# A change to a kernel

A Trainium2 kernel in raw Bass. Each change is traced through the code before it is run; then its result is given, and at the end why.

## The inputs

From the reference program:

~~~python
D_MODEL = 1024
BATCH = 1
SEQ = 1024
DEPTH = 1
HEAD_DIM = 64
HEADS_PER_GROUP = 4
DILATION_GROUPS = ((128, 1), (512, 4), (2048, 16))
N_GROUPS = len(DILATION_GROUPS)
ATTN_WIDTH = N_GROUPS * HEADS_PER_GROUP * HEAD_DIM
ATTN_OUT = HEADS_PER_GROUP * HEAD_DIM
ROPE_THETA = 500000.0
ROPE_DIM = HEAD_DIM // 4
NEG_BIG = -1e30
HYENA_WIDTH = D_MODEL // 2
HYENA_ORDER = 2
HYENA_EMB = 33
HYENA_BANDS = (HYENA_EMB - 1) // 2
HYENA_FILTER_HIDDEN = 64
HYENA_SHORT = 3
HYENA_DECAY_SHORT_PCT = 0.3
HYENA_DECAY_LONG_PCT = 1.5
HYENA_DECAY_TARGET = 1e-2
HYENA_FILTER_INIT = 0.05
PEER_HEADS = 8
PEER_NKEYS = 128
PEER_EXPERTS = PEER_NKEYS * PEER_NKEYS
PEER_KEY_DIM = 128
PEER_TOPK = 16
PEER_CHUNK = 128
N_BRANCH = 2
IN_WIDTH = (HYENA_ORDER + 1) * HYENA_WIDTH + 3 * ATTN_WIDTH + N_BRANCH * D_MODEL
DN_ALPHA = (2.0 * DEPTH) ** 0.25
DN_BETA = (8.0 * DEPTH) ** -0.25
ADA_INIT = 0.2
LN_EPS = 1e-5
kernel_name = 'hybrid_hyena_dilated_attn_peer_encoder'
def setup_inputs(seed: int = 0) -> dict:
    key = jax.random.key(seed)
    ks = jax.random.split(key, 32)
    f32 = jnp.float32
    def nrm(k, shape, scale):
        return jax.random.normal(k, shape, f32) * scale
    L, D, HW, HFH = DEPTH, D_MODEL, HYENA_WIDTH, HYENA_FILTER_HIDDEN
    return {
        'x': nrm(ks[0], (BATCH, SEQ, D), 1.0),
        'c': nrm(ks[1], (BATCH, D), 1.0),
        'positions': jnp.broadcast_to(jnp.arange(SEQ, dtype=jnp.int32)[None, :], (BATCH, SEQ)),
        'w_ada': nrm(ks[2], (L, D, 6 * D), ADA_INIT * D ** -0.5),
        'b_ada': nrm(ks[3], (L, 6 * D), 0.02),
        'w_in': nrm(ks[4], (L, D, IN_WIDTH), D ** -0.5),
        'hy_conv_w': nrm(ks[5], (L, HYENA_SHORT, 3 * HW), HYENA_SHORT ** -0.5),
        'hy_conv_b': nrm(ks[6], (L, 3 * HW), 0.02),
        'hy_f1_w': nrm(ks[7], (L, HYENA_EMB, HFH), HYENA_EMB ** -0.5),
        'hy_f1_b': nrm(ks[8], (L, HFH), 0.1),
        'hy_f1_freq': 1.0 + nrm(ks[9], (L, HFH), 0.01),
        'hy_f2_w': nrm(ks[10], (L, HFH, HFH), HFH ** -0.5),
        'hy_f2_b': nrm(ks[11], (L, HFH), 0.1),
        'hy_f2_freq': 1.0 + nrm(ks[12], (L, HFH), 0.01),
        'hy_f3_w': nrm(ks[13], (L, HFH, 2 * HYENA_ORDER * HW), HYENA_FILTER_INIT * HFH ** -0.5),
        'hy_bias': nrm(ks[14], (L, HYENA_ORDER, HW), 1.0),
        'w_branch_hyena': nrm(ks[15], (L, HW, D), HW ** -0.5),
        'w_branch_attn': nrm(ks[16], (L, ATTN_OUT, D), ATTN_OUT ** -0.5),
        'w_out': nrm(ks[17], (L, D, D), DN_BETA * D ** -0.5),
        'ln1_g': 1.0 + nrm(ks[18], (L, D), 0.01),
        'ln1_b': nrm(ks[19], (L, D), 0.01),
        'peer_wq': nrm(ks[20], (L, D, PEER_HEADS * 2 * PEER_KEY_DIM), D ** -0.5),
        'peer_keys': nrm(ks[21], (L, PEER_HEADS, 2, PEER_NKEYS, PEER_KEY_DIM), PEER_KEY_DIM ** -0.5),
        'peer_u': nrm(ks[22], (L, PEER_EXPERTS, D), D ** -0.5),
        'peer_v': nrm(ks[23], (L, PEER_EXPERTS, D), DN_BETA),
        'ln2_g': 1.0 + nrm(ks[24], (L, D), 0.01),
        'ln2_b': nrm(ks[25], (L, D), 0.01),
    }
def setup_inputs(seed=0):
    import zlib
    import numpy as np
    out = dict(_drawn_inputs(seed))
    spreads = {}
    factors = {'hy_f1_freq': 7.466, 'hy_f2_freq': 7.204, 'ln2_g': 5.715, 'ln2_b': 5.61}
    for name, (base, spread) in spreads.items():
        noise = np.random.default_rng([zlib.crc32(name.encode()), seed]).standard_normal(out[name].shape)
        drawn = base * np.exp(spread * noise) if base else spread * noise
        out[name] = jnp.asarray(drawn.astype(out[name].dtype))
    for name, factor in factors.items():
        out[name] = (out[name] * factor).astype(out[name].dtype)
    return out
~~~

## The kernel

This version passes the check below. Parts that the changes do not touch are left out, as marked.

~~~python
import math
from contextlib import ExitStack
import numpy as np
import concourse.bass as bass
from concourse import mybir
F32 = mybir.dt.float32
F32R = mybir.dt.float32r
F16 = mybir.dt.float16
I32 = mybir.dt.int32
U32 = mybir.dt.uint32
ALU = mybir.AluOpType
ACT = mybir.ActivationFunctionType
AX = mybir.AxisListType.X
P = 128
SEQ = 1024
D = 1024
KT = D // P
# ... lines 18 to 20 left out
HD = 64
SLOTS = 4
ROPE = 8
PH = 8
NK = 128
TOPK = 16
# ... lines 27 to 32 left out
QC = 384
MAGIC = 1.5 * 2.0 ** 23
TWO_PI = (6.28125, 0.0019340515136718750, 1.2556659146443102e-06)
class Chain:
    def __init__(self, eng, sem):
        self.eng, self.sem, self.base, self.n = eng, sem, 0, 0
    def link(self, ins, K=None):
        self.n += 1
        ins.then_inc(self.sem, 1)
        if K is None:
            self.eng.wait_ge(self.sem, self.base + self.n)
        else:
            hold(self.eng, K, self.sem, self.base + self.n)
# ... lines 46 to 48 left out
    def done(self, times):
        assert self.n == self.per, (self.n, self.per)
        self.base, self.n = self.start + times * self.per, 0
def hold(eng, K, sem, value):
    eng.wait_ge(sem, value)
    eng.sem_inc(K["passed"], 1)
# ... lines 55 to 77 left out
        chain.link(v.scalar_tensor_tensor(out=x, in0=turns, scalar=-part, in1=x, op0=ALU.mult, op1=ALU.add))
# ... lines 79 to 83 left out
    ctx = ExitStack()
# ... lines 85 to 184 left out
def stage_spectra(nc, S, K, T):
    ctx = ExitStack()
    with ctx:
# ... lines 188 to 202 left out
        near_ok, far_ok, stored = sem("near_ok"), sem("far_ok"), sem("stored")
# ... lines 204 to 374 left out
def stage_qkv(nc, S, K, T):
    ctx = ExitStack()
    with ctx:
# ... lines 378 to 387 left out
        rows = flat[:, 0:4 * QC].rearrange("p (a b) -> p a b", b=QC)
# ... lines 389 to 395 left out
        stored = [sem(f"stored{k}") for k in range(4)]
# ... lines 397 to 440 left out
        def _(pe):
# ... lines 442 to 445 left out
            def turn(i):
                pe.wait_ge(act_q, i + 1)
                pe.wait_ge(rot, i + 1)
                if i >= 4:
                    hold(pe, K, t_out, i - 3)
                for a in range(3):
                    last = nc.tensor.transpose(tps[:, i % 4, a * P:(a + 1) * P], rows[:, i % 4, a * P:(a + 1) * P], K["ident"][:, :])
                last.then_inc(t_mm, 1)
# ... lines 454 to 606 left out
def stage_mix(nc, S, K, T):
    ctx = ExitStack()
    with ctx:
# ... lines 610 to 624 left out
        weight, both = sb("weight", [P, 32]), sb("both", [P, HD])
# ... lines 626 to 654 left out
        beside, m = [], len(lead)
# ... lines 656 to 733 left out
        def _(pe):
# ... lines 735 to 745 left out
            def scores(n):
                if n:
                    hold(pe, K, s_used, n)
                if n < NEAR:
                    t = n // 2
                    for e in range(2):
                        rows = slice(HD * e, HD * e + HD)
# ... lines 753 to 758 left out
                rows = slice(HD * (hs % 2), HD * (hs % 2) + HD)
# ... lines 760 to 765 left out
            def turn(n):
                hold(pe, K, p_ok, n + 1)
                if n:
                    hold(pe, K, t_act, n)
                    hold(pe, K, t_dve, n)
                if n % SLOTS == 2 and n > NEAR + SLOTS:
                    hold(pe, K, yt_ok, (n - NEAR) // SLOTS)
                for i in range(width(n) // P):
                    last = nc.tensor.transpose(tps[:, i // 2, i % 2 * P:(i % 2 + 1) * P], prob[:, i * P:(i + 1) * P], K["ident"][:, :])
                last.then_inc(t_mm, 1)
# ... lines 776 to 981 left out
def stage_hyena(nc, S, K, T):
    ctx = ExitStack()
    with ctx:
# ... lines 985 to 1056 left out
        def _(pe):
            def turn(o, tt):
                for c in range(4):
                    last = nc.tensor.transpose(turned(tt)[:, c * P:(c + 1) * P],
                                               parity(yh[c])[:, tt // FT, (tt % FT) * P:(tt % FT + 1) * P], K["ident"][:, :])
                last.then_inc(tp, 1)
# ... lines 1063 to 1194 left out
    ctx = ExitStack()
# ... lines 1196 to 1305 left out
    ch.link(v.scalar_tensor_tensor(out=row, in0=row, scalar=stats[:, 12:13], in1=gain, op0=ALU.subtract, op1=ALU.mult))
    return v.scalar_tensor_tensor(out=row, in0=row, scalar=stats[:, 15:16], in1=base, op0=ALU.mult, op1=ALU.add)
def stage_out(nc, S, K, T):
    ctx = ExitStack()
    with ctx:
# ... lines 1311 to 1314 left out
        ln = sb("ln", [P, 2, D])
        x, row = sb("x", [P, 2, D]), sb("row", [P, 2, D])
        stats = sb("stats", [P, 16])
# ... lines 1318 to 1320 left out
        stored = [sem(f"stored{k}") for k in range(2)]
        ln_in, m_hi, m_lo, mm, chain_s = (sem(n) for n in ("ln_in", "m_hi", "m_lo", "mm", "chain"))
        x_used, var_ok, root_ok, row_ok, turned, u_ok = (sem(n) for n in ("x_used", "var_ok", "root_ok", "row_ok", "turned", "u_ok"))
        block = ctx.enter_context(nc.Block())
        rows = lambda t, n: t.rearrange("(a p) n -> a p n", p=P)[n]
# ... lines 1326 to 1341 left out
        def _(pe):
# ... lines 1343 to 1352 left out
            def turn(n):
                s = n % 2
                pe.wait_ge(row_ok, n + 1)
                pe.wait_ge(u_ok, n + 1)
                for k in range(KT):
                    last = nc.tensor.transpose(tps[:, 2 * s + k // 4, (k % 4) * P:(k % 4 + 1) * P],
                                               row[:, s, k * P:(k + 1) * P], K["ident"][:, :])
                last.then_inc(turned, 1)
# ... lines 1361 to 1410 left out
def stage_query(nc, S, K, T):
    ctx = ExitStack()
    with ctx:
# ... lines 1414 to 1427 left out
        stored = [sem(f"stored{k}") for k in range(2)]
        keys_in, u_hi, u_lo, w_hi, w_ok, mm, q_act, q_dve, s_mm, s_act, s_dve, back_mm, back_ok = (sem(n) for n in (
            "keys_in", "u_hi", "u_lo", "w_hi", "w_ok", "mm", "q_act", "q_dve", "s_mm", "s_act", "s_dve", "back_mm", "back_ok"))
        ut, ut_h, ut_l, gelu_a = K["ut"], K["ut_h"], K["ut_l"], K["gelu_a"]
# ... lines 1432 to 1462 left out
        def _(pe):
# ... lines 1464 to 1501 left out
            def ahead(a):
# ... lines 1503 to 1514 left out
        def _(act):
# ... lines 1516 to 1549 left out
            def split(a):
                act.wait_ge(ut_in[a % 2], 16 * (a // 2 + 1))
                nc.scalar.activation(ut_h[a][:, :, :], ut[:, a % 2, :, :], ACT.Copy).then_inc(ut_hi, 1)
# ... lines 1553 to 1565 left out
            act.dma_start(S["ahead"][0], gelu_a[:, 0, :]).then_inc(K["head_stored"][0], 16)
            gelu(1)
            act.wait_ge(gelu_ok, 4)
            act.dma_start(S["ahead"][1], gelu_a[:, 1, :]).then_inc(K["head_stored"][1], 16)
            for s in range(2):
                act.wait_ge(stored[s], 16 * (HP // 2 + 1))
        @block.vector
        def _(dve):
# ... lines 1574 to 1576 left out
            for h in range(2):
                cut = slice(h * HALF, (h + 1) * HALF)
                for k in range(KT):
                    dve.wait_ge(u_hi, KT * h + k + 1)
                    v.tensor_tensor(u_l[:, k, cut], K["u2"][:, k, cut], u_h[:, k, cut].bitcast(F32), ALU.subtract).then_inc(u_lo, 1)
# ... lines 1582 to 1588 left out
            def put(s, n):
                hold(dve, K, s_mm, n + 3)
                dve.wait_ge(stored[s], 16 * (n // 2 + 1))
                v.tensor_copy(sc[:, s, EARLY:KT, :], sps[:, 2 * s + 1, :].rearrange("p (a k) -> p a k", k=NK)).then_inc(s_dve, 1)
# ... lines 1593 to 1617 left out
PICKS = PH * TOPK
AT = 7
HEAD = 2
SPLITS = 3
FIRST = HEAD + AT * KT
BESIDE = NK - FIRST
GATHERED = 2
DENSE = SEQ - GATHERED * P
DT = DENSE // P
DH = DENSE // 2
SLOTS_G = 4
# ... lines 1629 to 1641 left out
def stage_select(nc, S, K, T):
    ctx = ExitStack()
    with ctx:
        sb = lambda n, s, d=F32: ctx.enter_context(nc.sbuf_tensor("se_" + n, s, d))
        sem = lambda n: ctx.enter_context(nc.semaphore("se_" + n))
# ... lines 1647 to 1659 left out
        got = [K["big"][:, r, :] for r in (0, 1, 2, 3, 6, 7)]
# ... lines 1661 to 1664 left out
        gelu_a = K["gelu_a"]
# ... lines 1666 to 1674 left out
        act_stored = [sem(f"act_stored{k}") for k in range(2)]
# ... lines 1676 to 1689 left out
        def _(sp):
# ... lines 1691 to 1700 left out
            sp.dma_start(steps[:, :, :, :].rearrange("p a j x -> p (a j x)"), T["steps"].partition_broadcast(P)).then_inc(small, 16)
            sp.dma_start(K["iota"][:, :], T["iota"][0:NK].partition_broadcast(P)).then_inc(small, 16)
# ... lines 1703 to 1711 left out
        def _(pool):
            def low(n):
                pool.wait_ge(ut_hi, n + 1)
                nc.gpsimd.tensor_tensor(ut_l[split_of(n)][:, :, :], ut[:, n % 2, :, :], ut_h[split_of(n)][:, :, :].bitcast(F32),
                                        ALU.subtract).then_inc(ut_ok, 1)
            def fetch(q):
                if q >= SLOTS_S:
                    pool.wait_ge(dot_ok, q - SLOTS_S + 1)
                nc.gpsimd.indirect_dma_start(got[q % SLOTS_S], None, T["urows"], picked(K, q)).then_inc(got_in[q % SLOTS_S], 16)
# ... lines 1721 to 1751 left out
        def _(act):
            def split(a):
                act.wait_ge(ut_in[a % 2], 16 * (a // 2 + 1))
                if a >= SPLITS:
                    act.wait_ge(a_mm, 2 * (a - SPLITS) + 2)
                nc.scalar.activation(ut_h[split_of(a)][:, :, :], ut[:, a % 2, :, :], ACT.Copy).then_inc(ut_hi, 1)
# ... lines 1758 to 1766 left out
            for a in range(AT * KT):
# ... lines 1768 to 1770 left out
                if a >= 2:
                    act.wait_ge(act_stored[slot], 16 * (a // 2))
# ... lines 1773 to 1779 left out
                act.dma_start(S["ahead"][HEAD + a], gelu_a[:, slot, :]).then_inc(act_stored[slot], 16)
# ... lines 1781 to 1784 left out
            for s in range(2):
                act.wait_ge(act_stored[s], 16 * (AT * KT // 2))
        @block.vector
        def _(dve):
# ... lines 1789 to 1816 left out
            def tokens(n):
# ... lines 1818 to 1847 left out
                v.tensor_tensor(e[:, s, :, :], cv[:, :, :], first, ALU.subtract).then_inc(e_in, 1)
# ... lines 1849 to 1865 left out
                spread = hit[:, :, :, :].rearrange("p a j (k h) -> p (a j) k h", h=PH)
# ... lines 1867 to 1894 left out
def stage_gates(nc, S, K, T):
    ctx = ExitStack()
    with ctx:
        sb = lambda n, s, d=F32: ctx.enter_context(nc.sbuf_tensor("ga_" + n, s, d))
        sem = lambda n: ctx.enter_context(nc.semaphore("ga_" + n))
        G = 4
        TW = 48
# ... lines 1902 to 1908 left out
        more = sb("rows", [P, 2, D])
        got = [more[:, 0, :], more[:, 1, :], flat[:, NK * TW:NK * TW + D], flat[:, NK * TW + D:NK * TW + 2 * D]]
        u_h, u_l = K["u_h"], K["u_l"]
        ut, ut_h, ut_l = K["ut"], K["ut_h"], K["ut_l"]
        gelu_a = K["gelu_a"]
# ... lines 1914 to 1918 left out
        stored = [sem(f"stored{k}") for k in range(2)]
        ut_in = [sem(f"ut_in{k}") for k in range(2)]
        act_stored = [sem(f"act_stored{k}") for k in range(2)]
        got_in = [sem(f"got_in{k}") for k in range(SLOTS_G)]
# ... lines 1923 to 1928 left out
        ROWS = (GATHERED * PICKS - SOON) // TURNS
# ... lines 1930 to 1943 left out
        def _(sp):
            def load(s, n):
                sp.wait_ge(ut_ok, n + 1)
                sp.dma_start(ut[:, s, :, :], T["utab"][n + FIRST]).then_inc(ut_in[s], 16)
            for n in range(1, BESIDE):
                load(n % 2, n)
            sp.wait_ge(stored[0], 16 * PIECES * (BLOCKS // 2))
            for n in range(2):
                sp.dma_start(K["vt"][:, n, :], T["vtab"][n]).then_inc(K["vt_in"][n], 16)
                sp.dma_start(K["c"][:, n, :], S["ahead"][n]).then_inc(K["c_in"][n], 16)
            sp.wait_ge(stored[1], 16 * PIECES * (BLOCKS // 2 - 1))
# ... lines 1955 to 1958 left out
        def _(pool):
            pool.sem_inc(dot_ok, SLOTS_G)
            for q in range(ROWS * TURNS):
                pool.wait_ge(dot_ok, q + 1)
                nc.gpsimd.indirect_dma_start(got[q % SLOTS_G], None, T["urows"],
                                             picked(K, SOON + q)).then_inc(got_in[q % SLOTS_G], 16)
# ... lines 1965 to 1990 left out
        def _(act):
            act.sem_inc(act_out, 4)
            act.sem_inc(gelu_ok, 4)
            for s in range(2):
                act.sem_inc(act_stored[s], 16)
            def split(n):
                act.wait_ge(ut_in[n % 2], 16 * ((n + 1) // 2))
                if n >= SPLITS:
                    act.wait_ge(a_mm, 2 * (n - SPLITS) + 6)
                nc.scalar.activation(ut_h[split_of(n)][:, :, :], ut[:, n % 2, :, :], ACT.Copy).then_inc(ut_hi, 1)
# ... lines 2001 to 2006 left out
            def gelu(a, n, h):
                act.wait_ge(a_mm, 2 * n + h + 5)
                nc.scalar.activation(gelu_a[:, a, h * DH:(h + 1) * DH], aps[:, 2 * a + h, 0:DH], ACT.Gelu).then_inc(gelu_ok, 1)
            def store(block, lo, hi, done):
                act.dma_start(S["gates"].rearrange("i j t -> j i t")[:, lo:hi, block * TW:(block + 1) * TW],
                              wide[block % 2][:, lo:hi, :]).then_inc(done, 16)
# ... lines 2013 to 2024 left out
            for n in range(BESIDE):
                i, q, a = n // TILES, n % TILES, n % 2
                if n + 2 < BESIDE:
                    split(n + 2)
                if n == BESIDE - 1:
                    act.wait_ge(dot_ok, SLOTS_G + ROWS * TURNS)
                    nc.scalar.activation(K["dots"][:, :, :], K["dots"][:, :, :], ACT.Gelu).then_inc(coef_ok, 1)
                act.wait_ge(act_stored[a], 16 * (n // 2 + 1))
                todo = list(groups_beside(q))
# ... lines 2034 to 2037 left out
                for h in range(2):
                    gelu(a, n, h)
                    for b in (todo[:-1], todo[-1:])[h]:
                        m = GROUPS * i + b
                        if m + AHEAD < BLOCKS * BLOCK:
                            weigh(m + AHEAD)
                        if m % BLOCK == 0 and m // BLOCK >= 2:
                            hold(act, K, stored[m // BLOCK % 2], 16 * PIECES * (m // BLOCK // 2))
                        scatter_out(m)
# ... lines 2047 to 2053 stand in the diff
                    store(block, NK // PIECES * c, NK // PIECES * (c + 1), stored[block % 2])
                if BLOCKS * BLOCK - 1 in todo:
                    assert not waiting
                    act.wait_ge(act_out, BLOCKS * BLOCK + 4)
                    for c, (lo, hi) in enumerate(((0, 2), (2, 8), (8, NK))):
                        store(BLOCKS - 1, lo, hi, K["last_gates"][c])
# ... lines 2060 to 2066 stand in the diff
            ch = Chain(dve, chain_s)
            dve.sem_inc(ut_ok, 3)
            w = K["sel"][:, 2, :]
            ch.link(v.tensor_copy(iota[:, :], K["iota"][:, :]))
            ch.link(v.tensor_scalar(gs[:, 1, :], w, GATE_SCALE, None, ALU.mult))
            ch.link(v.tensor_copy(gh16[:, :], gs[:, 1, :]))
            ch.link(v.tensor_copy(gs[:, 0, :], gh16[:, :]))
            ch.link(v.tensor_tensor(gs[:, 1, :], gs[:, 1, :], gs[:, 0, :], ALU.subtract))
            v.sem_inc(shares_ok, 1)
            def one_hot(m, b):
                dve.wait_ge(mm, m + 1)
                for t in range(G):
                    at = slice(m * G + t, m * G + t + 1)
                    v.tensor_scalar(second[:, b, t, :], iota[:, :], K["sel"][:, 1, at], None, ALU.is_equal)
                    if t in BY_ACT:
                        last = v.tensor_scalar(first[:, b, 0, t, :], iota[:, :], K["sel"][:, 0, at], None, ALU.is_equal)
                        continue
# ... lines 2084 to 2087 left out
            def dot(i, j):
                k, turn = j % SLOTS_G, ROWS // SLOTS_G * i + j // SLOTS_G
                dve.wait_ge(got_in[k], 16 * (turn + 1))
# ... lines 2091 to 2094 left out
            def low(n):
                dve.wait_ge(ut_hi, n)
                v.tensor_tensor(ut_l[split_of(n)][:, :, :], ut[:, n % 2, :, :], ut_h[split_of(n)][:, :, :].bitcast(F32),
                                ALU.subtract).then_inc(ut_ok, 1)
# ... lines 2099 to 2113 left out
def stage_values(nc, S, K, T, out):
    ctx = ExitStack()
    with ctx:
        sb = lambda n, s, d=F32: ctx.enter_context(nc.sbuf_tensor("va_" + n, s, d))
        sem = lambda n: ctx.enter_context(nc.semaphore("va_" + n))
        sums = K["sums"]
        GT = 4
        NG = NK // GT
        BODY = NG - 2
        vt, wt, c = K["vt"], K["wt"], K["c"]
        vt_h, vt_l = sb("vt_h", [P, 2, GT, D], F32R), sb("vt_l", [P, 2, GT, D], F32R)
        c_h, c_l = sb("c_h", [P, 2, GT, DENSE], F32R), sb("c_l", [P, 2, GT, DENSE], F32R)
        got = sb("rows", [P, SLOTS_G, D])
# ... lines 2127 to 2133 stand in the diff
        vt_hi, vt_ok, c_ok, c_hi, c_lo, f_mm, f_ok = (sem(n) for n in ("vt_hi", "vt_ok", "c_ok", "c_hi", "c_lo", "f_mm", "f_ok"))
        group_mm, done_mm, done_ok = (sem(n) for n in ("group_mm", "done_mm", "done_ok"))
        ln_in, x1_used, var_ok, root_ok, row_ok, stored, chain_s = (sem(n) for n in (
            "ln_in", "x1_used", "var_ok", "root_ok", "row_ok", "stored", "chain"))
        stay_ok, added_ok, gain_ok, scaled_ok, last_ok = (sem(n) for n in (
            "stay_ok", "added_ok", "gain_ok", "scaled_ok", "last_ok"))
        row_used = sem("row_used")
        got_in = [sem(f"got_in{k}") for k in range(SLOTS_G)]
        block = ctx.enter_context(nc.Block())
        rows = lambda t, n: t.rearrange("(a p) n -> a p n", p=P)[n]
        half = lambda h: slice(h * HALF, (h + 1) * HALF)
# ... lines 2145 to 2151 stand in the diff
            pair = tt if tt < STAY else STAY
            return fps[:, 2 * pair:2 * pair + 2, :]
        @block.sync
        def _(sp):
            def load(s, n):
                sp.wait_ge(c_lo, n + 1)
                sp.dma_start(c[:, s, :], S["ahead"][bass.ds(n, 1)][0]).then_inc(c_in[s], 16)
                sp.dma_start(wt[:, s, :], S["gates"][bass.ds(n, 1)][0]).then_inc(wt_in[s], 16)
                sp.wait_ge(vt_ok, n + 1)
                sp.dma_start(vt[:, s, :], T["vtab"][bass.ds(n, 1)][0]).then_inc(vt_in[s], 16)
            sp.wait_ge(K["last_gates"][1], 16)
            for n in range(2, 8):
                load(n % 2, n)
            sp.wait_ge(K["last_gates"][2], 16)
# ... lines 2166 to 2180 stand in the diff
                if n >= 2:
                    by_act = sum(STAYS[:n - 1])
                    if by_act:
                        pool.wait_ge(stay_ok, by_act)
                    if n - 1 - by_act:
                        pool.wait_ge(x1_used, n - 1 - by_act)
                pool.dma_start(x1[:, n % 2, :], rows(S["x1"], order[n])).then_inc(x1_in[n % 2], 16)
            pool.sem_inc(row_used, SLOTS_G)
            pool.wait_ge(c_lo, 4)
# ... lines 2190 to 2196 stand in the diff
                if n + 1 >= GATHERED:
                    pool.wait_ge(added_ok, n + 2 - GATHERED)
                row = sums[:, last_order[n], :]
                nc.gpsimd.tensor_tensor(row, row, ln[:, 1, :], ALU.add).then_inc(row_ok, 1)
        @block.tensor
        def _(pe):
            pe.sem_inc(group_mm, 2)
            def part(s, t, tt, h, first, last, into=None):
                return product3(nc, banks(tt if into is None else into)[:, h, :],
                                (c_h[:, s, t, tt * P:(tt + 1) * P], c_l[:, s, t, tt * P:(tt + 1) * P]),
                                (vt_h[:, s, t, half(h)], vt_l[:, s, t, half(h)]), first, last)
            def passing(s, g, j):
                pe.wait_ge(f_ok, STAY * g + j + 1)
                for h in range(2):
                    for t in range(GT):
                        last = part(s, t, STAY + j, h, t == 0, t == GT - 1)
                return last.then_inc(f_mm, 1)
            def staying(s, tt, last_group):
                for h in range(2):
                    for t in range(GT):
                        last = part(s, t, tt, h, False, last_group and t == GT - 1)
                return last
            def ready(g):
                pe.wait_ge(vt_ok, GT * g + GT + 2)
                pe.wait_ge(c_lo, GT * g + GT + 2)
            def group(s, g):
                ready(g)
                for j in range(STAY):
                    passing(s, g, j)
                    last = staying(s, j, False)
                last.then_inc(group_mm, 1)
            pe.wait_ge(f_ok, 1)
            for t in range(GT):
                pe.wait_ge(vt_ok, t + 3)
                pe.wait_ge(c_lo, t + 3)
                for tt in [STAY] + list(range(STAY - 1)):
                    for h in range(2):
                        last = part(0, t, tt, h, t == 0, tt == STAY and t == GT - 1)
                    if tt == STAY and t == GT - 1:
                        last.then_inc(f_mm, 1)
            for h in range(2):
                passing(0, 0, h + 1)
                for t in range(GT):
                    last = part(0, t, STAY - 1, h, t == 0, False)
            last.then_inc(group_mm, 1)
            group(1, 1)
            with pe.Fori(1, BODY // 2) as i:
                for s in range(2):
                    group(s, 2 * i + s)
            ready(BODY)
            pe.wait_ge(f_ok, STAY * BODY + 1)
            for h in range(2):
                for t in range(GT):
                    part(0, t, STAY, h, t == 0, False)
            for tt in range(STAY):
                staying(0, tt, False)
            ready(BODY + 1)
            def both(tt, into):
                for h in range(2):
                    for s in range(2):
                        for t in range(GT):
                            last = part(s, t, tt, h, s == 0 and t == 0, s == 1 and t == GT - 1, into)
                return last
            staying(1, STAY, True).then_inc(done_mm, 1)
            staying(1, 0, True).then_inc(done_mm, 1)
            pe.wait_ge(done_ok, 1)
            both(STAY + 1, STAY).then_inc(done_mm, 1)
# ... lines 2264 to 2270 stand in the diff
                act.wait_ge(group_mm, g + 1)
                act.wait_ge(vt_in[t % 2], GT // 2 * 16 * g + 16 * (t // 2 + 1))
                nc.scalar.activation(vt_h[:, s, t, :], vt[:, t % 2, :], ACT.Copy).then_inc(vt_hi, 1)
            def split_coef(s, g, t):
                act.wait_ge(group_mm, g + 1)
                act.wait_ge(c_ok, GT * g + t + 1)
                nc.scalar.activation(c_h[:, s, t, :], c[:, t % 2, :], ACT.Copy).then_inc(c_hi, 1)
            def split(s, g, t):
                split_value(s, g, t)
                split_coef(s, g, t)
            def stay(k):
                act.wait_ge(x1_in[k % 2], 16 * (k // 2 + 1))
                nc.scalar.activation(sums[:, order[k], :], x1[:, k % 2, :], ACT.Copy, scale=ALPHA).then_inc(stay_ok, 1)
            for t in range(GT):
                split_coef(0, 0, t)
                split_value(0, 0, t)
            for t in range(GT):
                split(1, 1, t)
            with act.Fori(1, NG // 2 - 1) as i:
# ... lines 2290 to 2310 stand in the diff
        def _(dve):
            v = nc.vector
            ch = Chain(dve, chain_s)
            dve.sem_inc(c_ok, 2)
            dve.sem_inc(c_lo, 2)
            dve.sem_inc(vt_ok, 2)
            dve.sem_inc(f_ok, 1)
            def coefficients(g, t):
                r = t % 2
                count = GT // 2 * 16 * g + 16 * (t // 2 + 1)
                dve.wait_ge(c_in[r], count)
                dve.wait_ge(wt_in[r], count)
                v.tensor_tensor(c[:, r, :], c[:, r, :], wt[:, r, :], ALU.mult).then_inc(c_ok, 1)
            def coef_low(s, g, t):
                dve.wait_ge(c_hi, GT * g + t + 1)
                v.tensor_tensor(c_l[:, s, t, :], c[:, t % 2, :], c_h[:, s, t, :].bitcast(F32), ALU.subtract).then_inc(c_lo, 1)
            def value_low(s, g, t):
                dve.wait_ge(vt_hi, GT * g + t + 1)
                v.tensor_tensor(vt_l[:, s, t, :], vt[:, t % 2, :], vt_h[:, s, t, :].bitcast(F32), ALU.subtract).then_inc(vt_ok, 1)
            def wide_banks(tt):
                return banks(tt).rearrange("p a b -> p (a b)")
            def add_sums(g, j):
                hold(dve, K, f_mm, STAY * g + j + 1)
                row = sums[:, GATHERED + STAY + j, :]
                v.tensor_tensor(row, row, wide_banks(STAY), ALU.add).then_inc(f_ok, 1)
            def first_sums(j):
                dve.wait_ge(f_mm, j + 1)
                v.tensor_copy(sums[:, GATHERED + STAY + j, :], wide_banks(STAY)).then_inc(f_ok, 1)
            def take_row(q):
                k, n = q % SLOTS_G, q % GATHERED
                dve.wait_ge(got_in[k], 16 * (q // SLOTS_G + 1))
                share = coef[:, n, q // GATHERED:q // GATHERED + 1]
                if q < GATHERED:
                    v.tensor_scalar(sums[:, n, :], got[:, k, :], share, None, ALU.mult).then_inc(row_used, 1)
                    return
                hold(dve, K, row_used, q - GATHERED + 1 + SLOTS_G)
                v.scalar_tensor_tensor(out=sums[:, n, :], in0=got[:, k, :], scalar=share, in1=sums[:, n, :],
# ... lines 2348 to 2370 stand in the diff
                    coefficients(0, t)
                coef_low(0, 0, t)
# ... lines 2373 to 2378 stand in the diff
            gate2 = K["ada_row"][:, 2:4, :].rearrange("p a b -> p (a b)")
            def residual(k):
                r, tt = sums[:, order[k], :], order[k] - GATHERED
                if 0 <= tt < STAY:
                    return
                if tt >= STAY:
                    dve.wait_ge(f_ok, 1 + STAY * (BODY - 1) + tt - STAY + 1)
                ch.link(v.tensor_tensor(r, r, gate2, ALU.mult))
# ... lines 2387 to 2427 stand in the diff
        S[name] = nc.dram_tensor("scratch_" + name, shape, dt, kind="Internal").ap()
    dram("spec", (2, KT, P, 2, HW))
    dram("cm", (CM_TILES, P, SEQ))
    dram("v", (SEQ, QKV // 3))
    dram("near", (SEQ, NEAR_ROW))
    dram("ya", (P, 2, SEQ))
    dram("x1", (SEQ, D))
    dram("scores", (KT - EARLY, P, 2 * PH, NK))
    dram("gates", (NK, NK, DENSE))
    dram("ahead", (NK, P, DENSE))
    ctx = ExitStack()
    with ctx:
        K = {}
        def keep(name, shape, dt=F32):
            K[name] = ctx.enter_context(nc.sbuf_tensor("k_" + name, shape, dt))
# ... lines 2443 to 2448 stand in the diff
        keep("sin", [P, KT, ROPE])
        keep("ada_col", [P, 4 * KT])
        keep("ada_row", [P, 4, HALF])
        keep("silu", [P, KT])
        early = ExitStack()
        with early:
# ... lines 2455 to 2463 left out
            K["wada"] = early.enter_context(nc.sbuf_tensor("k_wada", [P, ADA_BUFS, 2 * D], F32))
# ... lines 2465 to 2468 left out
        with (nc.sbuf_tensor("k_u1_h", [P, KT, SEQ], F32R) as u_h, nc.sbuf_tensor("k_u1_l", [P, KT, SEQ], F32R) as u_l,
              nc.sbuf_tensor("k_qk", [P, HEADS - KT, SEQ], F32) as qk):
# ... lines 2471 to 2477 left out
        with nc.sbuf_tensor("k_wo_h", [P, KT, D], F32R) as wo_h, nc.sbuf_tensor("k_wo_l", [P, KT, D], F32R) as wo_l:
# ... lines 2479 to 2485 left out
        with nc.sbuf_tensor("k_u_h", [P, KT, SEQ], F32R) as u_h, nc.sbuf_tensor("k_u_l", [P, KT, SEQ], F32R) as u_l:
            K["u_h"], K["u_l"] = u_h, u_l
            with nc.sbuf_tensor("k_u_row", [P, GATHERED, D], F32) as u_row, nc.sbuf_tensor("k_sel", [P, 3, DENSE], F32) as sel, \
                    nc.sbuf_tensor("k_iota", [P, NK], F32) as iota:
                K["u_row"], K["iota"] = u_row, iota
                K["sel"] = sel
                with nc.sbuf_tensor("k_ut", [P, 2, KT, P], F32) as ut, \
                        nc.sbuf_tensor("k_ut_h", [P, 2, KT, P], F32R) as ut_h, \
                        nc.sbuf_tensor("k_ut_l", [P, 2, KT, P], F32R) as ut_l, \
                        nc.sbuf_tensor("k_gelu_a", [P, 2, DENSE], F32) as gelu_a:
# ... lines 2496 to 2498 left out
                    with nc.sbuf_tensor("k_kv", [P, EARLY, 2 * PH, TOPK], F32) as kv, \
                            nc.sbuf_tensor("k_ki", [P, EARLY, 2 * PH, TOPK], U32) as ki:
# ... lines 2501 to 2504 left out
                    for n in ("c_in", "wt_in", "vt_in"):
                        K[n] = [late.enter_context(nc.semaphore(f"{n}{k}")) for k in range(2)]
# ... lines 2507 to 2513 left out
def layouts(x, c, positions, w_ada, b_ada, w_in, hy_conv_w, hy_conv_b, hy_f1_w, hy_f1_b, hy_f1_freq,
# ... lines 2515 to 2535 left out
    def table_cols(a):
        both = np.stack([np.cos(a), np.sin(a)]).astype(f)
        return both.reshape(2, KT, P, a.shape[1] // P, P).transpose(3, 2, 0, 1, 4)
    def table_rows(a):
        both = np.stack([np.cos(a), np.sin(a)]).astype(f)
# ... lines 2541 to 2560 left out
    half, own = np.arange(2)[None, :, None], np.arange(P)[None, None, :]
# ... lines 2562 to 2604 left out
    arrays, T = {}, {}
# ... lines 2606 to 2608 left out
        T[name] = nc.dram_tensor("in_" + name, a.shape, mybir.dt.from_np(a.dtype), kind="ExternalInput").ap()
# ... lines 2610 to 2612 left out
~~~

## The check

Each version is built for the chip and then run in the instruction-level simulator with its race detector on. The run must end, and the outputs must be finite and agree with the reference within bounds. A version can fail by a data race, a semaphore race, a deadlock, NaN or inf, wrong values, a read of memory that it has not written, or a refusal by the build. The simulator fills memory that was never written with NaN and refuses most reads of bytes that still belong to an earlier tile.

## Change 1, to the kernel above

~~~diff
--- before.py
+++ after.py
@@ -2047,7 +2047,8 @@
                         if m % BLOCK == BLOCK - 1 and m // BLOCK < BLOCKS - 1:
                             waiting += [(m // BLOCK, c, m) for c in range(PIECES)]
                 act.wait_ge(gelu_ok, 2 * n + 6)
-                act.dma_start(S["ahead"][n + FIRST], gelu_a[:, a, :]).then_inc(act_stored[a], 16)
+                done = act_stored[a] if n < BESIDE - 1 else K["last_ahead"]
+                act.dma_start(S["ahead"][n + FIRST], gelu_a[:, a, :]).then_inc(done, 16)
                 if waiting:
                     block, c, m = waiting.pop(0)
                     act.wait_ge(act_out, m + 5)
@@ -2060,7 +2061,7 @@
             act.wait_ge(stored[0], 16 * PIECES * (BLOCKS // 2))
             act.wait_ge(stored[1], 16 * PIECES * (BLOCKS // 2 - 1))
             for s in range(2):
-                act.wait_ge(act_stored[s], 16 * (BESIDE // 2 + 1))
+                act.wait_ge(act_stored[s], 16 * (BESIDE // 2 + 1 - s))
         @block.vector
         def _(dve):
             v = nc.vector
@@ -2127,7 +2128,7 @@
         coef = K["dots"]
         x1, mix = sb("x1", [P, 2, D]), K["edge"][:, 2 * D + 4 * DENSE:3 * D + 4 * DENSE]
         stats = sb("stats", [P, KT, 16])
-        ln = vt
+        ln = got[:, 0:2, :]
         fps = ctx.enter_context(nc.psum_tensor("va_fps", [P, 8, HALF], F32))
         pair = lambda n: [sem(f"{n}{k}") for k in range(2)]
         c_in, wt_in, vt_in, x1_in = K["c_in"], K["wt_in"], K["vt_in"], pair("x1_in")
@@ -2145,7 +2146,7 @@
         vrows = T["vtab"].rearrange("i j d -> (i j) d")
         STAY = DT // 2
         FINAL = [STAY, 0, STAY + 1, 1, STAY + 2, 2]
-        order = [GATHERED + tt for tt in FINAL] + list(range(GATHERED))
+        order = list(range(GATHERED)) + [GATHERED + tt for tt in FINAL]
         STAYS = [GATHERED <= t < GATHERED + STAY for t in order]
         last_order = list(range(GATHERED)) + [GATHERED + tt for tt in FINAL]
         def banks(tt):
@@ -2166,15 +2167,16 @@
             with sp.Fori(4, NK // 2 - 1) as i:
                 for s in range(2):
                     load(s, 2 * i + s)
+            sp.wait_ge(K["last_ahead"], 16)
             for n in range(2):
                 load(n, NK - 2 + n)
-            for n in range(KT):
-                if n < KT - 1:
-                    sp.wait_ge(row_ok, n + 1)
-                else:
-                    sp.wait_ge(last_ok, 1)
+            for n in range(KT - 1):
+                sp.wait_ge(row_ok, n + 1)
                 sp.dma_start(rows(out[0], last_order[n]), sums[:, last_order[n], :]).then_inc(stored, 16)
-            sp.wait_ge(stored, 16 * KT)
+            for h in range(2):
+                sp.wait_ge(last_ok, h + 1)
+                sp.dma_start(rows(out[0], last_order[KT - 1])[:, half(h)], sums[:, last_order[KT - 1], half(h)]).then_inc(stored, 16)
+            sp.wait_ge(stored, 16 * (KT + 1))
         @block.gpsimd
         def _(pool):
             def load_x1(n):
@@ -2190,7 +2192,11 @@
             for q in range(GATHERED * PICKS):
                 pool.wait_ge(row_used, q + 1)
                 nc.gpsimd.indirect_dma_start(got[:, q % SLOTS_G, :], None, vrows, picked(K, q)).then_inc(got_in[q % SLOTS_G], 16)
-            for n in range(KT):
+            for n in range(2):
+                load_x1(n)
+            pool.wait_ge(row_used, GATHERED * PICKS + SLOTS_G)
+            pool.dma_start(ln, T["ln"][2:4, :].partition_broadcast(P)).then_inc(ln_in, 16)
+            for n in range(2, KT):
                 load_x1(n)
             for n in range(KT - 1):
                 pool.wait_ge(scaled_ok, n + 1)
@@ -2211,10 +2217,12 @@
                     for t in range(GT):
                         last = part(s, t, STAY + j, h, t == 0, t == GT - 1)
                 return last.then_inc(f_mm, 1)
-            def staying(s, tt, last_group):
+            def staying(s, tt, last_group, by_half=None):
                 for h in range(2):
                     for t in range(GT):
                         last = part(s, t, tt, h, False, last_group and t == GT - 1)
+                    if h == 0 and by_half is not None:
+                        last.then_inc(by_half, 1)
                 return last
             def ready(g):
                 pe.wait_ge(vt_ok, GT * g + GT + 2)
@@ -2264,7 +2272,7 @@
             staying(1, 1, True).then_inc(done_mm, 1)
             pe.wait_ge(done_ok, 2)
             both(STAY + 2, 0).then_inc(done_mm, 1)
-            staying(1, 2, True).then_inc(done_mm, 1)
+            staying(1, 2, True, done_mm).then_inc(done_mm, 1)
         @block.scalar
         def _(act):
             def split_value(s, g, t):
@@ -2290,21 +2298,26 @@
                 for s in range(2):
                     for t in range(GT):
                         split(s, 2 * i + s, t)
-            for t in range(GT):
-                split(0, NG - 2, t)
-            for t in range(GT):
-                split(1, NG - 1, t)
-                if t < STAY:
-                    stay(2 * t + 1)
-            act.wait_ge(vt_ok, NK + 2)
-            act.dma_start(ln[:, :, :], T["ln"][2:4, :].partition_broadcast(P)).then_inc(ln_in, 16)
+            def root(n):
+                act.wait_ge(var_ok, n + 1)
+                nc.scalar.activation(stats[:, n, 14:15], stats[:, n, 13:14], ACT.Sqrt).then_inc(root_ok, 1)
             def scale_row(n):
                 act.wait_ge(gain_ok, n + 1)
                 row = sums[:, last_order[n], :]
                 nc.scalar.activation(row, row, ACT.Copy, scale=stats[:, n, 15:16]).then_inc(scaled_ok, 1)
-            for n in range(KT):
-                act.wait_ge(var_ok, n + 1)
-                nc.scalar.activation(stats[:, n, 14:15], stats[:, n, 13:14], ACT.Sqrt).then_inc(root_ok, 1)
+            for t in range(GT):
+                split(0, NG - 2, t)
+                if t == GT - 2:
+                    for n in range(GATHERED):
+                        root(n)
+            for t in range(GT):
+                split(1, NG - 1, t)
+                if t < STAY:
+                    stay(GATHERED + 2 * t + 1)
+                if t < GATHERED:
+                    scale_row(t)
+            for n in range(GATHERED, KT):
+                root(n)
                 if n < KT - 1:
                     scale_row(n)
         @block.vector
@@ -2348,23 +2361,29 @@
                                        op0=ALU.mult, op1=ALU.add).then_inc(row_used, 1)
             def rows_of(g):
                 return EDGE_ROWS.get(g, 9)
-            def turn(s, g, add):
+            def turn(s, g, add, beside=None):
                 start, count = sum(rows_of(b) for b in range(g)), rows_of(g)
                 def take_rows(place):
                     for j in range(count * place // (GT + 1), count * (place + 1) // (GT + 1)):
                         take_row(start + j)
                 for t in range(GT):
                     coefficients(g + 1, t)
+                    if g == 0 and t == 0:
+                        add(0)
                     take_rows(t)
+                    if beside:
+                        beside(t)
                     coef_low(1 - s, g + 1, t)
                     value_low(1 - s, g + 1, t)
-                    if t == 0:
+                    if g and t == 0:
                         add(0)
                     if t == 2:
                         add(1)
                 take_rows(GT)
+                if beside:
+                    beside(GT)
                 add(2)
-            EDGE_ROWS = {0: 4, 1: 8, BODY - 2: 6, BODY - 1: 4}
+            EDGE_ROWS = {0: 4, 1: 8, 2: 10, BODY - 1: 0}
             assert sum(rows_of(g) for g in range(BODY)) == GATHERED * PICKS
             for t in range(GT):
                 if t >= 2:
@@ -2373,6 +2392,7 @@
                 value_low(0, 0, t)
             for k in range(3):
                 dve.wait_ge(K["last_gates"][k], 16)
+            dve.wait_ge(K["last_ahead"], 16)
             turn(0, 0, first_sums)
             for g in range(1, BODY - 2):
                 turn(g % 2, g, lambda j: add_sums(g, j))
@@ -2387,41 +2407,72 @@
                 dve.wait_ge(x1_in[k % 2], 16 * (k // 2 + 1))
                 ch.link(v.scalar_tensor_tensor(out=r, in0=x1[:, k % 2, :], scalar=ALPHA, in1=r, op0=ALU.mult, op1=ALU.add))
                 v.sem_inc(x1_used, 1)
-            turn(0, BODY - 2, lambda j: add_sums(BODY - 2, j))
-            turn(1, BODY - 1, lambda j: add_sums(BODY - 1, j))
-            for t in range(GT):
-                coefficients(NG - 1, t)
-                residual(t)
-                coef_low(1, NG - 1, t)
-                value_low(1, NG - 1, t)
-            hold(dve, K, row_used, GATHERED * PICKS + SLOTS_G)
-            for k in range(GT, KT):
-                residual(k)
-            dve.wait_ge(ln_in, 16)
-            dve.wait_ge(stay_ok, STAY)
-            for n in range(KT):
-                tt = last_order[n] - GATHERED
-                r = sums[:, last_order[n], :]
-                if tt >= 0:
-                    hold(dve, K, done_mm, n - GATHERED + 1)
-                    ch.link(v.tensor_tensor(mix[:, :], wide_banks(0 if n == KT - 2 else tt), gate2, ALU.mult))
-                    v.sem_inc(done_ok, 1)
-                    ch.link(v.tensor_tensor(r, r, mix[:, :], ALU.add))
-                    v.sem_inc(added_ok, 1)
-                st = stats[:, n, :]
+            def measure(n):
+                st, r = stats[:, n, :], sums[:, last_order[n], :]
                 for h in range(2):
                     last = v.bn_stats(st[:, 6 * h:6 * h + 6], r[:, half(h)])
                 ch.link(last)
+                spread(n)
+            def spread(n):
+                st = stats[:, n, :]
                 ch.link(v.bn_aggr(st[:, 12:14], st[:, 0:12]))
                 v.tensor_scalar(st[:, 13:14], st[:, 13:14], EPS, None, ALU.add).then_inc(var_ok, 1)
+            def centre(n, h=slice(0, D)):
+                st, r = stats[:, n, :], sums[:, last_order[n], h]
+                return v.scalar_tensor_tensor(out=r, in0=r, scalar=st[:, 12:13], in1=ln[:, 0, h], op0=ALU.subtract, op1=ALU.mult)
+            def centred(n):
+                st = stats[:, n, :]
                 dve.wait_ge(root_ok, n + 1)
                 v.reciprocal(st[:, 15:16], st[:, 14:15])
-                centred = v.scalar_tensor_tensor(out=r, in0=r, scalar=st[:, 12:13], in1=ln[:, 0, :], op0=ALU.subtract, op1=ALU.mult)
-                if n < KT - 1:
-                    centred.then_inc(gain_ok, 1)
-                    continue
-                ch.link(centred)
-                v.scalar_tensor_tensor(out=r, in0=r, scalar=st[:, 15:16], in1=ln[:, 1, :], op0=ALU.mult, op1=ALU.add).then_inc(last_ok, 1)
+                centre(n).then_inc(gain_ok, 1)
+            def gathered_rows(t):
+                if t < 2:
+                    residual(t)
+                elif t == 2:
+                    for n in range(GATHERED):
+                        measure(n)
+                else:
+                    if t == 3:
+                        dve.wait_ge(ln_in, 16)
+                    centred(t - 3)
+            turn(0, BODY - 2, lambda j: add_sums(BODY - 2, j))
+            hold(dve, K, row_used, GATHERED * PICKS + SLOTS_G)
+            turn(1, BODY - 1, lambda j: add_sums(BODY - 1, j), gathered_rows)
+            for t in range(GT):
+                coefficients(NG - 1, t)
+                residual(GATHERED + t)
+                coef_low(1, NG - 1, t)
+                value_low(1, NG - 1, t)
+            for k in range(GATHERED + GT, KT):
+                residual(k)
+            dve.wait_ge(stay_ok, STAY)
+            for n in range(GATHERED, KT - 1):
+                tt = last_order[n] - GATHERED
+                r = sums[:, last_order[n], :]
+                hold(dve, K, done_mm, n - GATHERED + 1)
+                ch.link(v.tensor_tensor(mix[:, :], wide_banks(0 if n == KT - 2 else tt), gate2, ALU.mult))
+                v.sem_inc(done_ok, 1)
+                ch.link(v.tensor_tensor(r, r, mix[:, :], ALU.add))
+                v.sem_inc(added_ok, 1)
+                measure(n)
+                centred(n)
+            n = KT - 1
+            st = stats[:, n, :]
+            for h in range(2):
+                r = sums[:, last_order[n], half(h)]
+                hold(dve, K, done_mm, n - GATHERED + h + 1)
+                ch.link(v.tensor_tensor(mix[:, half(h)], wide_banks(FINAL[-1])[:, half(h)], gate2[:, half(h)], ALU.mult))
+                ch.link(v.tensor_tensor(r, r, mix[:, half(h)], ALU.add))
+                last = v.bn_stats(st[:, 6 * h:6 * h + 6], r)
+            ch.link(last)
+            spread(n)
+            dve.wait_ge(root_ok, n + 1)
+            ch.link(v.reciprocal(st[:, 15:16], st[:, 14:15]))
+            for h in range(2):
+                r = sums[:, last_order[n], half(h)]
+                ch.link(centre(n, half(h)))
+                v.scalar_tensor_tensor(out=r, in0=r, scalar=st[:, 15:16], in1=ln[:, 1, half(h)],
+                                       op0=ALU.mult, op1=ALU.add).then_inc(last_ok, 1)
 def build(nc, T, out, stages=None):
     S = {}
     def dram(name, shape, dt=F32):
@@ -2443,6 +2494,7 @@
         K["v_in"] = [ctx.enter_context(nc.semaphore(f"v_in{k}")) for k in range(4)]
         K["passed"] = ctx.enter_context(nc.semaphore("passed"))
         K["head_stored"] = [ctx.enter_context(nc.semaphore(f"head_stored{k}")) for k in range(HEAD)]
+        K["last_ahead"] = ctx.enter_context(nc.semaphore("last_ahead"))
         K["last_gates"] = [ctx.enter_context(nc.semaphore(f"last_gates{k}")) for k in range(3)]
         keep("ident", [P, P])
         keep("cos", [P, KT, ROPE])
~~~

### Trace

1. The diff, hunk by hunk.
 - `stage_gates`: the last `ahead` store (n = BESIDE-1) signals `K["last_ahead"]`; the end waits on `act_stored` become `16 * (BESIDE // 2 + 1 - s)`.
 - `ln` moves from `vt` to `got[:, 0:2, :]`; `order` puts the gathered rows first.
 - SP: waits on `last_ahead` before the last two loads; the last row is stored in halves under `last_ok` 1 and 2.
 - Pool: two `load_x1`, then the `ln` DMA, then the other six.
 - PE: `staying` may increment `done_mm` after half 0.
 - ACT: the `ln` DMA goes away; `root` and `scale_row` of rows 0 and 1 come earlier; `stay` indices shift by 2.
 - DVE: `turn` gets `beside`; new `EDGE_ROWS`; the ending is rewritten, the last row by halves.
 - `build`: a new semaphore `last_ahead`.

2. Constants: KT = 8, GATHERED = 2, DENSE = 768, DT = 6, STAY = 3, NG = 32, BODY = 30, FIRST = 2 + 56 = 58, BESIDE = 70, GATHERED * PICKS = 256.

3. `act_stored`. Each slot is preset to 16. Slot 0 stores at n = 0..68, 35 times: 16 + 560 = 576, waited as 16 * 36. Slot 1 stores at n = 1..67 on this semaphore, 34 times: 560, waited as 16 * 35. The store of n = 69 (row 127 of `ahead`) is now awaited in `stage_values`. SP reads row 127 in `load(1, 127)` after `sp.wait_ge(K["last_ahead"], 16)`. The loop before it covers `2 * i + s` up to 125, so nothing reads row 127 earlier. The DRAM side closes.

4. Can `gelu_a` slot 1 be overwritten while that store still reads it? If the `va_` tensors take the space of the freed ones in the order written, `u_h` and `u_l` give way to `vt_h` and `vt_l`, and `gelu_a` slot 1 lies at about 111104..114176 from there, inside `c_l[:, 1]` (102400..114688). `c_l[:, 1]` is first written in `turn(0, 0, first_sums)`, after `dve.wait_ge(K["last_ahead"], 16)`. The lines that place the late tensors are left out, so the placement is not certain, but the printed wait fits it.

5. `order` becomes [0, 1, 5, 2, 6, 3, 7, 4], so `STAYS` is true at k = 3, 5, 7. ACT calls `stay(GATHERED + 2 * t + 1)` for t = 0..2: k = 3, 5, 7, which matches. `load_x1`: n = 2 waits `x1_used` 1; n = 4 waits 3 (k = 0, 1, 2); n = 5 waits `stay_ok` 1 and `x1_used` 3; n = 7 waits `stay_ok` 2 and `x1_used` 4. Each slot is free by then. DVE gives `x1_used` at k = 0, 1, 2, 4, 6, in that order. Closed.

6. `EDGE_ROWS` = {0: 4, 1: 8, 2: 10, 29: 0}, with 26 groups of 9: 22 + 234 = 256, so the assertion holds. All gathers are consumed before `turn(1, BODY - 1, ...)`, after `hold(dve, K, row_used, GATHERED * PICKS + SLOTS_G)`, 260 = 4 + 256. `ln` overwrites `got` slots 0 and 1 after Pool's wait for the same 260; each `take_row` increments at its completion. DVE reads `ln` after `dve.wait_ge(ln_in, 16)`. Closed.

7. Does the early work block in a circle? In `turn(1, 29)`, `beside(2)` measures rows 0 and 1 and raises `var_ok` to 2. ACT runs `root(0)`, `root(1)` after `split(0, 30, 2)`, which needs `c_ok` 123, given by `coefficients(30, 2)` just before `beside(2)`, and `group_mm` 31, which needs group 28, fed by turns 27 and 28. DVE's `beside(3)` then finds `root_ok`. `add_sums(29, 0)` needs group 29's first pass, fed by turn 28. No circle.

8. `done_mm`: `staying(1, STAY)` 1, `staying(1, 0)` 2, `both(STAY + 1, ...)` 3, `staying(1, 1)` 4, `both(STAY + 2, 0)` 5, then tile 2's half 0 gives 6 and its end 7. DVE holds n - 1 for n = 2..6 (1..5), and 6 and 7 for the last halves. While DVE reads half 0, PE writes half 1, a different bank of the pair, as `banks(tt)[:, h, :]` shows. `done_ok` is needed at 1 and 2 and gets five. Closed.

9. `scaled_ok`: ACT scales rows 0 and 1 in the last splits and rows 2..6 in the final loop, `if n < KT - 1`. That is 7, and Pool's `pool.wait_ge(scaled_ok, n + 1)` for n = 0..6 needs up to 7. `gain_ok` comes from `centred` for rows 0..6, also 7. These agree.

10. `added_ok` is Pool's other wait. The unchanged loop reads `if n + 1 >= GATHERED: pool.wait_ge(added_ok, n + 2 - GATHERED)`, inside `for n in range(KT - 1)`. At n = 1 it needs 1, at n = 3 it needs 3, at n = 6 it needs 6. In the version before, `v.sem_inc(added_ok, 1)` ran for every n with tt >= 0, n = 2..7: six increments, the sixth from the last row. In the new text the increment stands only in `for n in range(GATHERED, KT - 1):`, n = 2..6: five. The block for `n = KT - 1` has `ch.link(v.tensor_tensor(r, r, mix[:, half(h)], ALU.add))` with no `added_ok`.

11. Could a preset make up the sixth? The presets are `row_used` on Pool, `group_mm` on PE, and `c_ok`, `c_lo`, `vt_ok`, `f_ok` on DVE; ACT's part begins with `def split_value` and has none. The semaphore is created in this stage, by `"stay_ok", "added_ok", "gain_ok", "scaled_ok", "last_ok"`. The bodies of `stage_values` are all printed, in the listing or the hunks, and no other line names it. It stops at 5.

12. Consequence: Pool passes n = 5 (needs 5), then waits at n = 6 for 6. `row_ok` stays at 6. SP's `for n in range(KT - 1): sp.wait_ge(row_ok, n + 1)` stops at n = 6, needing 7. The last row's `last_ok` increments arrive, but SP never reaches their waits, and output row tile `last_order[6]` is never stored. The Trainium skill's page on debugging hangs names exactly this class, an unsatisfiable semaphore wait.

13. Remaining places: the half-row tail links each dependent step through `ch`, and SP's count 16 * 9 equals 7 + 2 stores. Operands there are SBUF and one PSUM input on VectorE; Pool's add reads only SBUF. No earlier certain fault shows.

14. Weighing: the one uncertain spot is the unseen placement beside `gelu_a`, which has a fitting wait. The missing sixth `added_ok` increment is met on every schedule, near the end of the run. The forecast is a hang with Pool stuck at n = 6.

Verdict before the run: it deadlocks (chance of passing: 3 in 100).

### Result

The version deadlocked.

~~~text
DeadlockException: Deadlock detected!
simulate(): machine quiescent with 6 timeline(s) still parked — deadlock:
  The program has branches, so an instruction said to be still to come may never run.
  Core 0: PL is stuck at I-30023 (TensorTensor, kernel.py:2206): va_added_ok (Sem210) is 5 and must be >= 6. Everything found on this core that adds to it has run; DVE I-33503 (EventSemaphore, just before kernel.py:2413) is the last in program order.
  Core 0: SP is stuck at I-28951 (DMACopy, kernel.py:2175): va_row_ok (Sem206) is 6 and must be >= 7. PL I-30023 (TensorTensor, kernel.py:2206) would add 1, but PL is stuck at it.
  Core 0: PE is stuck at I-33548 (EventSemaphore, just after kernel.py:58): barrier_Pool_Activation_PE_DVE_SP_release (Sem97) is 0 and must be >= 1. PL I-33555 (EventSemaphore) would add 4, but comes 4 instructions after I-30023, where PL is stuck.
  Core 0: DVE is stuck at I-33550 (EventSemaphore, just after kernel.py:2474): barrier_Pool_Activation_PE_DVE_SP_release (Sem97) is 0 and must be >= 1. PL I-33555 (EventSemaphore) would add 4, but comes 4 instructions after I-30023, where PL is stuck.
  Core 0: ACT is stuck at I-33546 (EventSemaphore, just after kernel.py:2303): barrier_Pool_Activation_PE_DVE_SP_release (Sem97) is 0 and must be >= 1. PL I-33555 (EventSemaphore) would add 4, but comes 4 instructions after I-30023, where PL is stuck.
~~~

## Trying a fix

Steps 10 to 12 found this fault: va_added_ok stays at 5 where PL needs 6 at I-30023, so va_row_ok stays at 6 and SP cannot pass 7. The split last row must supply the sixth increment after both adds, which keeps Pool's pacing unchanged.

~~~diff
--- before.py
+++ after.py
@@ -2466,4 +2466,5 @@
                 last = v.bn_stats(st[:, 6 * h:6 * h + 6], r)
             ch.link(last)
+            v.sem_inc(added_ok, 1)
             spread(n)
             dve.wait_ge(root_ok, n + 1)
~~~

The sixth increment follows five from the same engine and waits on nothing from Pool, so Pool's last add runs, `row_ok` reaches 7 and SP stores row 6 and both halves, 9 stores for 144. The `done_ok`, `scaled_ok` and `gain_ok` counts already suffice. The remaining risk is a race or wrong value in the new ordering that the hang hid, chiefly in the moved `ln` and the final stores; it looks small. Chance of passing: 91 in 100.

The patched version passed the check.

The run confirms that the sixth increment ends the wait and that the final stores give correct values; the patched version was not run on a chip. The patch cures the fault. "waits on nothing from Pool" is false: DVE's `stay_ok` and `x1_in` waits need Pool's earlier `load_x1` loads. "must supply" is too strong: `scaled_ok` already orders the row. Pool's last add still waits for the last row's adds, as before the change. "keeps Pool's pacing unchanged" is not exact: the new increment stands after `ch.link(last)`, so Pool's last add now waits for the last row's `bn_stats` as well.

## Why change 1 failed

A wait above the sum of all increments never ends. The code and the message show this, and the skill's page on hangs lists unsatisfiable semaphore waits as a cause, so a chip would hang too (not run).

Before the change the last row went through the same DVE loop over `range(KT)` as the others, so its trip reached `v.sem_inc(added_ok, 1)`.

The trace in hindsight. The forecast was right. Steps 10 and 11 decided it and hold: the demand of Pool's last trip is above the increments, and no preset makes up the difference. Step 12 holds too, and named the chain that the message prints.

Recounted: 22 + 234 = 256 rows, `c_ok` 123, seven `done_mm` increments, nine stores. Step 4 rested partly on left-out lines about where the late tensors lie, and said so. The failing run reached the end of DVE's, PE's and ACT's work, which settles in the simulator that step 7's early rows cause no circle. The patched version passed, so no second fault showed behind the hang, and SP's count of nine stores in step 13 was met.

To carry over. When the last trip of a loop is peeled into its own block, recount every semaphore that the old body incremented against the largest value any engine waits for, including waits in loops that the change left untouched.
